# A change to a kernel

A Trainium2 kernel in Tile for eight cores. Each change is traced through the code before it is run; then its result is given, and at the end why.

## The inputs

From the reference program:

~~~python
D_MODEL = 1024
BATCH = 1
SEQ = 512
DEPTH = 2
HEAD_DIM = 64
N_SLOTS = 8
DILATED_GROUPS = ((128, 1), (512, 4), (2048, 16))
N_GROUPS = len(DILATED_GROUPS)
HALF_SPAN = 64
BLK = 64
ATT_WIDTH = N_SLOTS * HEAD_DIM
QKV_WIDTH = N_GROUPS * 3 * ATT_WIDTH
ALIBI_MAX = 8.0
POOL_WINDOWS = (2, 4, 8, 16)
POOL_GROUP = 128
POOL_WIDTH = len(POOL_WINDOWS) * POOL_GROUP
IN_WIDTH = QKV_WIDTH + POOL_WIDTH + 2 * D_MODEL
D_FF = -(-8 * D_MODEL // (3 * 256)) * 256
ALPHA = (2 * DEPTH) ** 0.25
BETA = (8 * DEPTH) ** -0.25
LN_EPS = 1e-5
N_MOD = 6
kernel_name = "hybrid_dilated_attn_pool_deepnorm_adaln"
_drawn_inputs = setup_float32
def setup_float32(seed: int = 0) -> dict:
    key = jax.random.key(0)
    ks = jax.random.split(key, 20)
    f32 = jnp.float32
    nrm = lambda k, shape, s: jax.random.normal(k, shape, f32) * s
    L = DEPTH
    return {
        "x": nrm(ks[0], (BATCH, SEQ, D_MODEL), 1.0),
        "c": nrm(ks[1], (BATCH, D_MODEL), 1.0),
        "w_ada": nrm(ks[2], (L, D_MODEL, N_MOD * D_MODEL), 0.2 * D_MODEL ** -0.5),
        "b_ada": nrm(ks[3], (L, N_MOD * D_MODEL), 0.01),
        "w_in": nrm(ks[4], (L, D_MODEL, IN_WIDTH), D_MODEL ** -0.5),
        "w_pool_mix": nrm(ks[5], (L, len(POOL_WINDOWS), POOL_GROUP, POOL_GROUP), POOL_GROUP ** -0.5),
        "pool_scale": 1.0 + nrm(ks[6], (L, POOL_WIDTH), 0.1),
        "w_att_out": nrm(ks[7], (L, ATT_WIDTH, D_MODEL), ATT_WIDTH ** -0.5),
        "w_pool_out": nrm(ks[8], (L, POOL_WIDTH, D_MODEL), POOL_WIDTH ** -0.5),
        "w_o": nrm(ks[9], (L, D_MODEL, D_MODEL), BETA * D_MODEL ** -0.5),
        "ln1_g": 1.0 + nrm(ks[10], (L, D_MODEL), 0.05),
        "ln1_b": nrm(ks[11], (L, D_MODEL), 0.02),
        "w_ffn_in": nrm(ks[12], (L, D_MODEL, 2 * D_FF), D_MODEL ** -0.5),
        "w_ffn_out": nrm(ks[13], (L, D_FF, D_MODEL), BETA * D_FF ** -0.5),
        "ln2_g": 1.0 + nrm(ks[14], (L, D_MODEL), 0.05),
        "ln2_b": nrm(ks[15], (L, D_MODEL), 0.02),
    }
def setup_float32(seed=0):
    import zlib
    import numpy as np
    out = dict(_drawn_inputs(seed))
    spreads = {}
    factors = {'b_ada': 6.908}
    for name, (base, spread) in spreads.items():
        noise = np.random.default_rng([zlib.crc32(name.encode()), seed]).standard_normal(out[name].shape)
        drawn = base * np.exp(spread * noise) if base else spread * noise
        out[name] = __import__('jax').numpy.asarray(drawn.astype(out[name].dtype))
    for name, factor in factors.items():
        out[name] = (out[name] * factor).astype(out[name].dtype)
    return out
def setup_inputs():
    return {k: jnp.asarray(v).astype(jnp.bfloat16) for k, v in setup_float32(0).items()}
~~~

## The kernel

This version passes the check below. Parts that the changes do not touch are left out, as marked.

~~~python
# ... lines 1 to 4 stand in the diff
import concourse.tile as tile
from concourse import mybir
BF = mybir.dt.bfloat16
F32 = mybir.dt.float32
ALU = mybir.AluOpType
AF = mybir.ActivationFunctionType
AX = mybir.AxisListType
ET = mybir.EngineType
GROUPS = [list(range(8))]
L = 2
D = 1024
# ... lines 16 to 19 left out
SET_EXP = "exp_and_others"
SET_LN = "natural_log_exp_and_others"
# ... lines 22 to 30 left out
def _tables():
    l1 = np.arange(128)
# ... lines 33 to 35 left out
    for ph in range(4):
# ... lines 37 to 44 left out
        for i, (a, pk) in enumerate(nat):
# ... lines 46 to 74 left out
def kernel(tc, ins, outs):
# ... lines 76 to 82 left out
    eye_d = nc.inline_tensor(eye_np, name="eye")
    pid = nc.sync.partition_id()
    V, A, G, T = nc.vector, nc.scalar, nc.gpsimd, nc.tensor
    with contextlib.ExitStack() as stack:
        stack.enter_context(tc.manual_schedule())
        cst = stack.enter_context(tc.sbuf_pool(name="cst", bufs=1))
        wts = stack.enter_context(tc.sbuf_pool(name="wts", bufs=2))
        act = stack.enter_context(tc.sbuf_pool(name="act", bufs=1))
        rot = stack.enter_context(tc.sbuf_pool(name="rot", bufs=2))
        psp = stack.enter_context(tc.psum_pool(name="psp", bufs=8))
        def ps(name, shape=(128, 512), dt=F32):
            return psp.tile(list(shape), dt, name=name, tag="ps")
        rows = cst.tile([128, 2, 128], BF, name="rows")
        V.memset(rows[:], 0.0)
# ... lines 97 to 112 stand in the diff
        w_in, wap, wpo, mix, w_o, w_fi, w_fo = [], [], [], [], [], [], []
        def w_in_view(l):
            v = ins["w_in"][l].rearrange("(k p) n -> p k n", p=128)
            return v, v[:, :, 0:4608].rearrange("p k (g j n) -> p k g j n", g=3, j=3)
        QK = ((0, 0, 0), (64, 1, 0), (128, 0, 1), (192, 1, 1), (256, 2, 0), (320, 2, 1))
        def load_qk(l, which):
            v, qkv = w_in_view(l)
            if len(w_in) == l:
                w_in.append(wts.tile([128, 8, 896], BF, name=f"w_in{l}", tag="w_in"))
            t = w_in[l]
            for lo, g, j in which:
                nc.sync.dma_start(out=t[:, :, lo : lo + 64], in_=qkv[:, :, g, j, bass.ds(pid * 64, 64)])
        def load_v(l):
            v, qkv = w_in_view(l)
            t = w_in[l]
            nc.sync.dma_start(out=t[:, :, 384:448], in_=qkv[:, :, 0, 2, bass.ds(pid * 64, 64)])
            nc.sync.dma_start(out=t[:, :, 448:512], in_=v[:, :, bass.ds(pid * 64 + 4608, 64)])
            for lo, g in ((512, 1), (576, 2)):
                nc.sync.dma_start(out=t[:, :, lo : lo + 64], in_=qkv[:, :, g, 2, bass.ds(pid * 64, 64)])
        def load_gates(l):
            v, qkv = w_in_view(l)
            t = w_in[l]
            for a in range(2):
                for i in range(2):
                    nc.sync.dma_start(
                        out=t[:, 4 * i : 4 * i + 4, 640 + a * 128 : 768 + a * 128],
                        in_=v[:, 4 * i : 4 * i + 4, bass.ds(pid * 128 + (5120 + 1024 * a), 128)],
                    )
        def load_mid(l):
            t = wts.tile([128, 8, 128], BF, name=f"wap{l}", tag="wap")
            nc.sync.dma_start(out=t[0:64, :, :], in_=ins["w_att_out"][l].rearrange("(r p) n -> p r n", p=64)[:, :, bass.ds(pid * 128, 128)])
            wap.append(t)
            t = wts.tile([128, 4, 128], BF, name=f"wpo{l}", tag="wpo")
            nc.sync.dma_start(out=t[:], in_=ins["w_pool_out"][l].rearrange("(g p) n -> p g n", p=128)[:, :, bass.ds(pid * 128, 128)])
            wpo.append(t)
            t = wts.tile([128, 4, 128], BF, name=f"mix{l}", tag="mix")
            nc.sync.dma_start(out=t[:], in_=ins["w_pool_mix"][l].rearrange("g c d -> c g d"))
            mix.append(t)
            t = wts.tile([128, D], BF, name=f"w_o{l}", tag="w_o")
            nc.sync.dma_start(out=t[:], in_=ins["w_o"][l])
            w_o.append(t)
        def load_ffn(l):
# ... lines 155 to 165 left out
            w_fo.append(t)
        ngate = [0]
        def dma_gate(src):
            t = cst.tile([1, 16], src.dtype, name=f"gate{ngate[0]}")
            ngate[0] += 1
            nc.sync.dma_start(out=t[:], in_=src)
        load_qk(0, QK[0:3])
# ... lines 173 to 178 stand in the diff
        V.memset(mean_w[:], 1.0 / D)
        mean_f = cst.tile([128, 128], F32, name="mean_f")
        V.memset(mean_f[:], 1.0 / D)
        mvs = []
        for h in range(2):
            t = cst.tile([128, 32], BF, name=f"mv{h}")
# ... lines 185 to 188 left out
        G.memset(wcol[:], 0.0)
        qk01 = [act.tile([128, 640], BF, name=f"{n}01") for n in ("q", "k")]
        qk2 = [act.tile([128, 512], BF, name=f"{n}2") for n in ("q", "k")]
        for t in qk01:
            V.memset(t[:, 0:16], 0.0)
            V.memset(t[:, 528:544], 0.0)
# ... lines 195 to 212 stand in the diff
            for j in range(8 * n):
                T.matmul(p[:, j : j + 1], ada[l][:, (8 * lo + j) * 128 : (8 * lo + j + 1) * 128], scb[:], start=True, stop=True)
            mine = cst.tile([128, 8 * n], F32, name=f"pmm{l}{lo}")
            V.tensor_copy(mine[:], p[:, 0 : 8 * n])
            return mine
        def mod_gather(l, lo, n, mine):
            every = cst.tile([128, 8, 8 * n], F32, name=f"pme{l}{lo}")
            with tc.collective(replica_groups=GROUPS, shared_outs=[every[:]], sems=1) as cc:
                inc = cc.remote_dma_broadcast_einops(every[:], mine[:], remote_sem=cc.sems[0], repeat="R p f -> S p R f")
                cc.wait_inc(cc.sems[0], inc, acquire=[every[:]])
            return every
        def mod_finish(l, lo, n, every):
            tot = cst.tile([128, 8 * n], F32, name=f"pmt{l}{lo}")
            V.tensor_reduce(out=tot[:], in_=every[:].rearrange("p r f -> p f r"), axis=AX.X, op=ALU.add)
            for m in range(lo, lo + n):
                one = 1.0 if m in (1, 2, 4, 5) else 0.0
                V.scalar_tensor_tensor(
# ... lines 230 to 235 stand in the diff
                self.cm = tc.collective(replica_groups=GROUPS, shared_outs=[t[:] for t in dsts], sems=2)
                self.cc = self.cm.__enter__()
            def go(self, h, src, **pattern):
                d = self.dsts[h][:]
                inc = self.cc.remote_dma_broadcast_einops(d, src, remote_sem=self.cc.sems[h], **pattern)
# ... lines 241 to 256 left out
        class Prep:
            def __init__(self, name, i, g, b, s1=None, s0=None):
                self.i, self.double = i, s1 is not None
                if self.double:
                    gs = cst.tile([128, 8], F32, name=f"gs{i}")
# ... lines 262 to 267 stand in the diff
                    ag = cst.tile([128, 8], F32, name=f"ag{i}")
                    V.tensor_scalar(out=ag[:], in0=g, scalar1=ALPHA, scalar2=None, op0=ALU.mult)
# ... lines 270 to 276 stand in the diff
        class Boundary:
            def __init__(self, name, h, prep):
                self.name, self.h, self.p = name, h, prep
            def sums(self, xres, rcv):
                yps = ps(f"y_{self.name}", (128, 8, 32))
                T.matmul(yps[:], eye[:], xres[:], start=True, stop=False, **kw)
                for r in range(8):
                    T.matmul(yps[:], eye[:], rcv[:, r, :].rearrange("p (m t) -> p m t", m=8), start=False, stop=r == 7, **kw)
                y = self.y = rot.tile([128, 8, 2, 32], BF, name="ysq")
                A.activation(out=y[:, :, 0, :], in_=yps[:], func=AF.Copy)
                V.tensor_tensor(out=y[:, :, 1, :], in0=y[:, :, 0, :], in1=y[:, :, 0, :], op=ALU.mult)
                self.yg = rot.tile([128, 8, 32], BF, name="yg")
# ... lines 289 to 340 stand in the diff
            def bc(self, t):
                return t[:].unsqueeze(1).to_broadcast([128, 8, 32])
            def output(self, out_view=None):
                q = ps(f"q_{self.name}", (128, 8, 32))
                for k in range(8):
                    T.matmul(q[:, k, :], self.p.rowst[:, k, :], mvs[self.h][:], start=True, stop=True)
                if not self.p.double:
# ... lines 348 to 356 left out
            def residual(self):
                mb = self.small("mb", BF)
                V.tensor_copy(mb[:], self.ms[:])
                cen = rot.tile([128, 8, 32], BF, name="cen")
                V.tensor_tensor(out=cen[:], in0=self.y[:, :, 0, :], in1=self.bc(mb), op=ALU.subtract)
                V.tensor_tensor(out=cen[:], in0=cen[:], in1=self.bc(self.rb), op=ALU.mult)
                V.tensor_tensor(out=cen[:], in0=cen[:], in1=self.p.ag[:], op=ALU.mult)
                x = rot.tile([128, 8, 32], BF, name=f"xres{self.h}")
                V.tensor_tensor(out=x[:], in0=cen[:], in1=self.p.ab[:], op=ALU.add)
                return x
# ... lines 367 to 370 left out
        def h_tiles(name):
            return [act.tile([128, 8, 256], BF, name=f"hT{h}_{name}", tag=f"hT{h}") for h in range(2)]
        tx = ps("tx", (128, 8, 64), BF)
        for k in range(8):
            T.transpose(tx[:, k, :], xin[:, k * 128 : (k + 1) * 128], eye[0:64, 0:64])
# ... lines 376 to 381 stand in the diff
            T.matmul(est[:], mean_w[:], ey[:, k, :, :], start=k == 0, stop=k == 7)
        pmm = mod_partial(0, 0, 2)
# ... lines 384 to 389 stand in the diff
        V.scalar_tensor_tensor(out=ev[:], in0=est[:, 1, :], scalar=EPS, in1=emsq[:], op0=ALU.add, op1=ALU.subtract)
        A.activation(out=er[:], in_=ev[:], func=AF.Ln)
        A.activation(out=erb[:], in_=er[:], func=AF.Exp, scale=-0.5)
        A.preload_act_table_set(SET_EXP)
        ez = act.tile([128, 8, 64], BF, name="ez")
        V.tensor_tensor(out=ez[:], in0=ey[:, :, 0, :], in1=est[:, 0, :].unsqueeze(1).to_broadcast([128, 8, 64]), op=ALU.subtract)
        V.tensor_tensor(out=ez[:], in0=ez[:], in1=erb[:].unsqueeze(1).to_broadcast([128, 8, 64]), op=ALU.mult)
        mod_finish(0, 0, 2, every)
        hT = h_tiles("l0")
        ex = Exchange(hT)
        xres = []
        for h in range(2):
            t = slice(32 * h, 32 * h + 32)
            w = rot.tile([128, 8, 32], BF, name="w")
            V.tensor_tensor(out=w[:], in0=ez[:, :, t], in1=mod[:, 0, 1, :].unsqueeze(2).to_broadcast([128, 8, 32]), op=ALU.mult)
            hh = rot.tile([128, 8, 32], BF, name="hown")
            V.tensor_tensor(out=hh[:], in0=w[:], in1=mod[:, 0, 0, :].unsqueeze(2).to_broadcast([128, 8, 32]), op=ALU.add)
            ex.go(h, flat(hh), **GATHER)
        ex.close()
        for h in range(2):
            x = rot.tile([128, 8, 32], BF, name=f"xres{h}")
# ... lines 411 to 426 stand in the diff
        colB = cst.tile([128, 128], F32, name="colB")
        V.tensor_copy(colB[:], tB[:])
        lnv = colB[:, 0:64].rearrange("p (i l k) -> p i l k", i=4, l=2)
        bnds = [(lnv[:, 0, 0, :], lnv[:, 1, 0, :]), (lnv[:, 2, 0, :], lnv[:, 3, 0, :]), (lnv[:, 0, 1, :], lnv[:, 1, 1, :])]
        prod = cst.tile([128, 3, 5, 8], F32, name="prod")
        for i, (g, b) in enumerate(bnds):
            V.tensor_copy(prod[:, i, 0, :], g)
            V.tensor_copy(prod[:, i, 1, :], b)
            for j, (x0, x1) in enumerate(((g, g), (g, b), (b, b))):
# ... lines 436 to 445 stand in the diff
            s = cst.tile([128, 4, 8, 128], BF, name=f"stat{i}", tag="stat", bufs=2)
            for j in range(4):
                G.tensor_copy(s[:, j, :, :], stat_cols[i][:, j, :].unsqueeze(2).to_broadcast([128, 8, 128]))
            stat.append(s)
        def make_cols(i):
            g, b = bnds[i]
# ... lines 452 to 461 left out
            V.tensor_scalar(out=cols[:, 2, :], in0=prod[:, i, 2, :], scalar1=h2[:], scalar2=sc2, op0=ALU.subtract, op1=ALU.mult)
            gb = cst.tile([128, 8], F32, name=f"gb{i}")
            V.tensor_scalar(out=gb[:], in0=prod[:, i, 3, :], scalar1=K(3), scalar2=sc2, op0=ALU.subtract, op1=ALU.mult)
            gk = cst.tile([128, 8], F32, name=f"gk{i}")
# ... lines 466 to 495 stand in the diff
                self.kc = act.tile([64, 8, 4, 16], BF, name=f"kc{l}", tag="kc")
                self.vT0 = act.tile([128, 8, 4, 16], BF, name=f"vT0{l}", tag="vT0")
                self.vT1 = act.tile([128, 4, 8, 16], BF, name=f"vT1{l}", tag="vT1")
# ... lines 499 to 501 left out
            def inproj(self, h, b):
# ... lines 503 to 507 left out
                pv = p[:].rearrange("p (r e j) -> p r e j", r=8, e=2)
                phase = lambda t: t.rearrange("p (e r j) -> p r e j", e=2, r=8)
                f2 = slice(2 * h, 2 * h + 2)
                if b == 0:
                    A.activation(out=phase(qk01[0][:, 16 + 256 * h : 272 + 256 * h]), in_=pv, func=AF.Copy)
                elif b == 1:
                    V.tensor_copy(phase(qk01[1][:, 16 + 256 * h : 272 + 256 * h]), pv)
                    A.activation(out=self.kc[:, :, f2, :], in_=pv[0:64], func=AF.Copy)
                elif b == 2:
                    A.activation(out=phase(qk2[0][64:128, 256 * h : 256 * h + 256]), in_=pv[0:64], func=AF.Copy)
                    V.tensor_copy(phase(qk2[1][64:128, 256 * h : 256 * h + 256]), pv[64:128])
# ... lines 519 to 538 stand in the diff
                            q01[0:64, n0 + 32 * s : n0 + 32 * s + 32],
                            k01[0:64, 32 * s : 32 * s + 512].rearrange("d (p w) -> d p w", p=4)[:, :, 0:64],
                            start=True, stop=True,
# ... lines 542 to 562 stand in the diff
            def scores(self, half):
                l = self.l
                q01, k01 = qk01
                q2, k2 = qk2
                pA, pB = ps(f"tA{l}{half}"), ps(f"tB{l}{half}")
                phs = (2 * half, 2 * half + 1)
# ... lines 569 to 586 left out
                for i, ph in enumerate(phs):
                    n0, m0 = 16 + 128 * ph, 128 * ph
# ... lines 589 to 620 left out
            def pooling(self):
# ... lines 622 to 635 left out
            def values(self, half):
# ... lines 637 to 639 left out
                first = set()
# ... lines 641 to 644 left out
                for g in (1, 2):
                    for dst in (po, pz):
                        for i in range(2):
                            ph = 2 * half + i
# ... lines 649 to 664 left out
            def pool_weights(self):
                l = self.l
                pmx = ps(f"pmx{l}", (128, 4, 128), BF)
                for g in range(4):
                    T.transpose(pmx[:, g, :], mix[l][:, g, :], eye[:])
                mixs = rot.tile([128, 4, 128], BF, name="mixs", bufs=1)
                V.tensor_tensor(
                    out=mixs[:], in0=pmx[:], in1=colB[:, 64 + 4 * l : 68 + 4 * l].unsqueeze(2).to_broadcast([128, 4, 128]), op=ALU.mult
                )
                self.mixs = mixs
# ... lines 675 to 700 left out
        def partial(name, terms, part, lo=0, hi=4):
            for i in range(lo, hi):
# ... lines 703 to 707 left out
                dst = part[:, :, 2 * i : 2 * i + 2, :].rearrange("p s m t -> p m s t")
                src = p[:].rearrange("p (m s t) -> p m s t", m=2, s=8)
                if i % 2 == 0:
                    A.activation(out=dst, in_=src, func=AF.Copy)
                else:
                    V.tensor_copy(dst, src)
        def part_tiles(name):
            return [act.tile([128, 8, 8, 32], BF, name=f"{name}{h}", tag=f"part{h}") for h in range(2)]
        def rcv_tiles(name):
# ... lines 717 to 723 stand in the diff
            for a in range(2):
                p = ps(f"f{l}{h}{i}{a}", (128, 256))
                for k in range(8):
                    T.matmul(p[0:n, :], w_fi[l][:, k, a, 128 * i : 128 * i + n], hv[:, :, k, :], start=k == 0, stop=k == 7)
                pp.append(p)
                if a == 0:
                    t = rot.tile([128, 256], BF, name="ft")
# ... lines 731 to 738 stand in the diff
        def ffn_terms(l, hid):
            def term(i):
# ... lines 741 to 874 stand in the diff
                pend = bds[1]
        fall = [wts.tile([32, 8, D], BF, name=f"fall{h}", tag=("w_in", "w_fi")[h], bufs=(2, 1)[h]) for h in range(2)]
        ov = out[0].rearrange("(r j f) d -> j f r d", r=8, f=4)
        ex = Exchange(fall)
        def finish(h, o):
            to = ps(f"to{h}", (32, D), BF)
            for k in range(8):
                T.transpose(to[:, 128 * k : 128 * k + 128], o[:, k, :], eye[:])
            fin = act.tile([32, D], BF, name=f"fin{h}", tag=f"hT{h}")
            A.activation(out=fin[:], in_=to[:], func=AF.Copy)
# ... lines 885 to 891 stand in the diff
        finish(1, bds[1].output())
        ex.close()
~~~

## The check

Each version is built for the chip and then run in the instruction-level simulator with its race detector on. The run must end, and the outputs must be finite and agree with the reference within bounds. A version can fail by a data race, a semaphore race, a deadlock, NaN or inf, wrong values, a read of memory that it has not written, or a refusal by the build. The simulator fills memory that was never written with NaN and refuses most reads of bytes that still belong to an earlier tile. Tile gives a tile its slot at its first write; tiles of one tag take their slots in the order in which the code first writes them, while other ready work may be reordered; a deadlock over slots is found when the kernel is built.

## Change 1, to the kernel above

~~~diff
--- before.py
+++ after.py
@@ -1,4 +1,5 @@
 import contextlib
+import itertools
 import numpy as np
 import ml_dtypes
 import concourse.bass as bass
@@ -97,16 +98,17 @@
         A.preload_act_table_set(SET_EXP)
         eye = cst.tile([128, 128], BF, name="eye")
         A.dma_start(out=eye[:], in_=eye_d[:, :])
-        nc.sync.dma_start(out=rows[0:1, 0, :], in_=ins["c"][:, :])
         xin = act.tile([64, D], BF, name="xin")
         A.dma_start(out=xin[:], in_=ins["x"][0])
-        nc.sync.dma_start(out=rows[32:128, 0, :], in_=ins["b_ada"].rearrange("l (m p) -> (l m) p", p=128))
         def load_ada(l, ms):
             t = ada[l]
             for m in ms:
                 nc.sync.dma_start(out=t[:, m * D : (m + 1) * D], in_=ins["w_ada"][l][:, m * D : (m + 1) * D])
         ada = [wts.tile([128, 6 * D], BF, name=f"ada{l}", tag="ada", bufs=1) for l in range(1)]
+        ccol = cst.tile([128, 1], BF, name="ccol")
+        nc.sync.dma_start(out=ccol[:], in_=ins["c"].rearrange("o p -> p o"))
         load_ada(0, (0, 1))
+        nc.sync.dma_start(out=rows[32:128, 0, :], in_=ins["b_ada"].rearrange("l (m p) -> (l m) p", p=128))
         for i, nm in enumerate(("ln1_g", "ln1_b", "ln2_g", "ln2_b")):
             G.dma_start(out=rows[i * 16 : i * 16 + 16, 1, :], in_=ins[nm].rearrange("l (k p) -> (l k) p", p=128))
         G.dma_start(out=rows[64:72, 1, :], in_=ins["pool_scale"].rearrange("l (g p) -> (l g) p", p=128))
@@ -173,6 +175,9 @@
         tsd = act.tile([128, 1280], BF, name="tsd", tag="apR0")
         ttd = act.tile([128, 512], BF, name="ttd", tag="apR1")
         slp = cst.tile([128, 3], F32, name="slp")
+        warm_src = cst.tile([128, 512], BF, name="warm_src")
+        G.memset(warm_src[:], 0.0)
+        uid = itertools.count()
         ones = cst.tile([128, 128], BF, name="ones")
         V.memset(ones[:], 1.0)
         mean_w = cst.tile([128, 128], BF, name="mean_w")
@@ -195,18 +200,14 @@
         dms = [act.tile([128, 160], BF, name=f"dm{i}") for i in range(4)]
         for t in dms:
             G.memset(t[:], 0.0)
-        tA = ps("tA", (128, 128), BF)
-        T.transpose(tA[:], rows[:, 0, :], eye[:])
-        colA = cst.tile([128, 128], F32, name="colA")
-        V.tensor_copy(colA[:], tA[:])
-        bada = colA[:, 32:128].rearrange("p (l m k) -> p l m k", l=2, m=6)
         th = cst.tile([128, 1], F32, name="th")
-        A.activation(out=th[:], in_=colA[:, 0:1], func=AF.Tanh, scale=0.5)
+        A.activation(out=th[:], in_=ccol[:], func=AF.Tanh, scale=0.5)
         sc = cst.tile([128, 1], F32, name="sc")
-        V.scalar_tensor_tensor(out=sc[:], in0=th[:], scalar=1.0, in1=colA[:, 0:1], op0=ALU.add, op1=ALU.mult)
+        V.scalar_tensor_tensor(out=sc[:], in0=th[:], scalar=1.0, in1=ccol[:], op0=ALU.add, op1=ALU.mult)
         scb = cst.tile([128, 1], BF, name="scb")
         V.tensor_scalar(out=scb[:], in0=sc[:], scalar1=0.5, scalar2=None, op0=ALU.mult)
-        A.preload_act_table_set(SET_LN)
+        colA = cst.tile([128, 128], F32, name="colA")
+        bada = colA[:, 32:128].rearrange("p (l m k) -> p l m k", l=2, m=6)
         mod = cst.tile([128, L, 6, 8], F32, name="mod")
         def mod_partial(l, lo, n):
             p = ps(f"pm{l}{lo}")
@@ -230,6 +231,10 @@
                     out=mod[:, l, m, :], in0=tot[:, (m - lo) * 8 : (m - lo) * 8 + 8], scalar=one, in1=bada[:, l, m, :], op0=ALU.add, op1=ALU.add
                 )
         kw = dict(skip_group_check=True)
+        def warm(n):
+            p = ps(f"warm{next(uid)}")
+            for _ in range(n):
+                T.matmul(p[:], eye[:], warm_src[:], start=True, stop=True)
         class Exchange:
             def __init__(self, dsts):
                 self.dsts = dsts
@@ -262,6 +267,8 @@
                     V.tensor_tensor(out=gs[:], in0=g, in1=s1, op=ALU.mult)
                     bs = cst.tile([128, 8], F32, name=f"bs{i}")
                     V.tensor_tensor(out=bs[:], in0=b, in1=s1, op=ALU.mult)
+                    V.scalar_tensor_tensor(out=bs[:], in0=s1, scalar=kk[:, i, 1:2], in1=bs[:], op0=ALU.mult, op1=ALU.subtract)
+                    V.tensor_scalar(out=bs[:], in0=bs[:], scalar1=-1.0, scalar2=None, op0=ALU.mult)
                     self.rowst = make_rows(name, [gs[:], bs[:], s1])
                     self.ge = expand(f"ge{name}", gs[:], "ge")
                     self.sh = expand(f"sh{name}", s0, "sh")
@@ -270,7 +277,7 @@
                     ab = cst.tile([128, 8], F32, name=f"ab{i}")
                     V.tensor_scalar(out=ab[:], in0=b, scalar1=ALPHA, scalar2=None, op0=ALU.mult)
                     self.ag, self.ab = expand(f"age{i}", ag[:], "age"), expand(f"abe{i}", ab[:], "abe")
-                    self.stat, self.c4, self.k1 = stat[i], c4[:, i : i + 1], kk[:, i, 1:2]
+                    self.stat, self.c4 = stat[i], c4[:, i : i + 1]
                 else:
                     self.rowst = make_rows(name, [g, b])
                     self.ge = expand(f"ge{name}", g, "ge")
@@ -289,52 +296,48 @@
                 V.tensor_tensor(out=self.yg[:], in0=y[:, :, 0, :], in1=self.p.ge[:], op=ALU.mult)
             def stats(self):
                 st = self.st = ps(f"st_{self.name}", (128, 6, 32))
-                y = self.y
+                y, sw = self.y, self.p.double and self.p.stat
+                first = True
+                for i in range(3 if self.p.double else 0):
+                    for k in range(8):
+                        T.matmul(st[:, 2 + i, :], sw[:, i, k, :], y[:, k, 0, :], start=first, stop=k == 7, **kw)
+                        first = False
                 for k in range(8):
-                    T.matmul(st[:, 0:2, :], mean_w[:], y[:, k, :, :], start=k == 0, stop=k == 7, **kw)
+                    T.matmul(st[:, 0:2, :], mean_w[:], y[:, k, :, :], start=first, stop=k == 7, **kw)
+                    first = False
                 if self.p.double:
-                    sw = self.p.stat
                     for k in range(8):
                         T.matmul(st[:, 5, :], sw[:, 3, k, :], y[:, k, 1, :], start=False, stop=k == 7, **kw)
-                    for i in (2, 0, 1):
-                        for k in range(8):
-                            T.matmul(st[:, 2 + i, :], sw[:, i, k, :], y[:, k, 0, :], start=False, stop=k == 7, **kw)
             def small(self, n, dt=F32):
                 return rot.tile([128, 32], dt, name=n)
             def chain(self):
                 st, mv = self.st, mvs[self.h]
-                ms, msq = self.small("ms"), self.small("msq")
+                ms, msq, v1, l1, r = (self.small(n) for n in ("ms", "msq", "v1", "l1", "r"))
+                rb = self.rb = self.small("rb", BF)
                 A.activation(out=msq[:], in_=st[:, 0, :], func=AF.Square)
                 A.activation(out=ms[:], in_=st[:, 0, :], func=AF.Copy)
-                v1 = self.small("v1")
                 V.scalar_tensor_tensor(out=v1[:], in0=st[:, 1, :], scalar=EPS, in1=msq[:], op0=ALU.add, op1=ALU.subtract)
-                l1 = self.small("l1")
+                if self.p.double:
+                    mp, c2, an, u = (self.small(n) for n in ("mp", "c2", "an", "u1"))
+                    A.activation(out=c2[:], in_=st[:, 2, :], func=AF.Square)
                 A.activation(out=l1[:], in_=v1[:], func=AF.Ln)
-                r = self.small("r")
                 A.activation(out=r[:], in_=l1[:], func=AF.Exp, scale=-0.5)
+                A.activation(out=rb[:], in_=l1[:], func=AF.Exp, scale=-0.5)
                 if self.p.double:
-                    mp, cs, c2, an = (self.small(n) for n in ("mp", "cs", "c2", "an"))
-                    V.tensor_copy(cs[:], st[:, 2, :])
                     V.tensor_tensor(out=mp[:], in0=st[:, 4, :], in1=ms[:], op=ALU.mult)
-                    V.tensor_tensor(out=c2[:], in0=cs[:], in1=cs[:], op=ALU.mult)
                     V.tensor_tensor(out=mp[:], in0=mp[:], in1=c2[:], op=ALU.add)
                     V.tensor_tensor(out=an[:], in0=st[:, 5, :], in1=mp[:], op=ALU.subtract)
-                    u = self.small("u1")
                     V.tensor_tensor(out=u[:], in0=r[:], in1=an[:], op=ALU.mult)
                     V.scalar_tensor_tensor(out=mv[0:1, :], in0=ms[0:1, :], scalar=-1.0, in1=r[0:1, :], op0=ALU.mult, op1=ALU.mult)
                     V.tensor_tensor(out=u[:], in0=st[:, 3, :], in1=u[:], op=ALU.add)
-                    m2 = self.small("m2")
-                    V.tensor_tensor(out=m2[64:65, :], in0=cs[64:65, :], in1=r[64:65, :], op=ALU.mult)
+                    V.scalar_tensor_tensor(out=mv[64:65, :], in0=st[64:65, 2, :], scalar=-1.0, in1=r[64:65, :], op0=ALU.mult, op1=ALU.mult)
                     V.tensor_tensor(out=u[:], in0=u[:], in1=r[:], op=ALU.mult)
-                    V.tensor_scalar(out=mv[64:65, :], in0=m2[64:65, :], scalar1=self.p.k1[64:65, :], scalar2=-1.0, op0=ALU.add, op1=ALU.mult)
                     l2 = self.small("l2")
                     A.activation(out=l2[:], in_=u[:], func=AF.Ln, bias=self.p.c4)
                     self.r2 = self.small("r2", BF)
                     A.activation(out=self.r2[:], in_=l2[:], func=AF.Exp, scale=-0.5)
                 else:
                     V.scalar_tensor_tensor(out=mv[0:1, :], in0=ms[0:1, :], scalar=-1.0, in1=r[0:1, :], op0=ALU.mult, op1=ALU.mult)
-                self.rb = self.small("rb", BF)
-                V.tensor_copy(self.rb[:], r[:])
                 self.ms = ms
                 self.v = rot.tile([128, 8, 32], BF, name="v")
                 V.tensor_tensor(out=self.v[:], in0=self.yg[:], in1=self.bc(self.rb), op=ALU.mult)
@@ -376,6 +379,7 @@
         txv = tx[:].rearrange("p k (j f) -> p k f j", f=4)
         ey = act.tile([128, 8, 2, 64], BF, name="ey")
         A.activation(out=ey[:, :, 0, :].rearrange("p k (f j) -> p k f j", f=4), in_=txv, func=AF.Copy)
+        A.preload_act_table_set(SET_LN)
         V.tensor_tensor(out=ey[:, :, 1, :], in0=ey[:, :, 0, :], in1=ey[:, :, 0, :], op=ALU.mult)
         est = ps("est", (128, 2, 64))
         for k in range(8):
@@ -384,6 +388,10 @@
         dma_gate(pmm[0:1, 0:16])
         load_qk(0, QK[3:6])
         every = mod_gather(0, 0, 2, pmm)
+        tA = ps("tA", (128, 128), BF)
+        T.transpose(tA[:], rows[:, 0, :], eye[:])
+        V.tensor_copy(colA[:], tA[:])
+        warm(10)
         emsq, ev, er = (cst.tile([128, 64], F32, name=n) for n in ("emsq", "ev", "er"))
         erb = cst.tile([128, 64], BF, name="erb")
         A.activation(out=emsq[:], in_=est[:, 0, :], func=AF.Square)
@@ -411,16 +419,36 @@
             V.tensor_scalar(out=x[:], in0=ey[:, :, 0, 32 * h : 32 * h + 32], scalar1=ALPHA, scalar2=None, op0=ALU.mult)
             xres.append(x)
         dma_gate(hh[0:1, 0, 0:16])
-        load_v(0)
-        load_gates(0)
         nc.sync.dma_start(out=slp[:], in_=slopes_d[bass.ds(pid, 1)].rearrange("o p g -> (o p) g"))
         nc.sync.dma_start(out=tsd[:], in_=ts_d[:, :])
         nc.sync.dma_start(out=ttd[:], in_=tt_d[:, :])
+        load_v(0)
+        load_gates(0)
         load_ada(0, (2, 3, 4, 5))
         poolm = cst.tile([128, 400], BF, name="poolm")
         nc.sync.dma_start(out=poolm[:], in_=pool_d[bass.ds(pid // 2, 1)].rearrange("o p g -> (o p) g"))
         load_mid(0)
         load_ffn(0)
+        biasS = cst.tile([128, 1280], BF, name="biasS")
+        biasT = cst.tile([128, 512], BF, name="biasT")
+        def make_bias():
+            for dst, src, n0 in ((biasS, tsd, 1024), (biasT, ttd, 256)):
+                for g, (a, b) in enumerate(((0, n0), (n0, n0 + 128), (n0 + 128, n0 + 256))):
+                    V.tensor_scalar(out=dst[:, a:b], in0=src[:, a:b], scalar1=slp[:, g : g + 1], scalar2=None, op0=ALU.mult)
+        c_eye = eye[:].unsqueeze(1).to_broadcast([128, 8, 128])
+        def gate_diag(l, m, name):
+            gc = cst.tile([128, 8], F32, name=f"gc_{name}")
+            V.tensor_scalar(out=gc[:], in0=mod[:, l, m, :], scalar1=0.5, scalar2=None, op0=ALU.mult)
+            dg = rot.tile([128, 8, 128], BF, name="dg", bufs=1)
+            G.tensor_tensor(out=dg[:], in0=c_eye, in1=gc[:].unsqueeze(2).to_broadcast([128, 8, 128]), op=ALU.mult)
+            return dg
+        def gate_rows(dg, name):
+            gr = rot.tile([128, D], BF, name="gr", bufs=1)
+            for i in range(2):
+                p = ps(f"gr_{name}{i}")
+                T.matmul(p[:], ones[:], dg[:, 4 * i : 4 * i + 4, :].rearrange("p k n -> p (k n)"), start=True, stop=True)
+                A.activation(out=gr[:, 512 * i : 512 * i + 512], in_=p[:], func=AF.Copy)
+            return gr
         vo = [act.tile([128, 4, 128], BF, name=f"vo{g}") for g in range(3)]
         tB = ps("tB", (128, 128), BF)
         T.transpose(tB[:], rows[:, 1, :], eye[:])
@@ -436,10 +464,7 @@
                 V.tensor_tensor(out=prod[:, i, 2 + j, :], in0=x0, in1=x1, op=ALU.mult)
         psum5 = cst.tile([128, 15], F32, name="psum5")
         V.tensor_reduce(out=psum5[:], in_=prod[:].rearrange("p i j k -> p (i j) k"), axis=AX.X, op=ALU.add)
-        pk = ps("pk")
-        T.matmul(pk[:, 0:15], mean_f[:], psum5[:], start=True, stop=True)
         kk = cst.tile([128, 3, 5], F32, name="kk")
-        V.tensor_copy(kk[:].rearrange("p i j -> p (i j)"), pk[:, 0:15])
         c4 = cst.tile([128, 3], F32, name="c4")
         stat, stat_cols = [], []
         def make_stat(i):
@@ -466,30 +491,14 @@
             V.tensor_scalar(out=gk[:], in0=cols[:, 0, :], scalar1=K(1), scalar2=2.0, op0=ALU.mult, op1=ALU.mult)
             V.tensor_tensor(out=cols[:, 1, :], in0=gb[:], in1=gk[:], op=ALU.subtract)
             stat_cols.append(cols)
-        for i in range(3):
-            make_cols(i)
-        make_stat(0)
-        make_stat(1)
-        biasS = cst.tile([128, 1280], BF, name="biasS")
-        biasT = cst.tile([128, 512], BF, name="biasT")
-        def make_bias():
-            for dst, src, n0 in ((biasS, tsd, 1024), (biasT, ttd, 256)):
-                for g, (a, b) in enumerate(((0, n0), (n0, n0 + 128), (n0 + 128, n0 + 256))):
-                    V.tensor_scalar(out=dst[:, a:b], in0=src[:, a:b], scalar1=slp[:, g : g + 1], scalar2=None, op0=ALU.mult)
-        c_eye = eye[:].unsqueeze(1).to_broadcast([128, 8, 128])
-        def gate_diag(l, m, name):
-            gc = cst.tile([128, 8], F32, name=f"gc_{name}")
-            V.tensor_scalar(out=gc[:], in0=mod[:, l, m, :], scalar1=0.5, scalar2=None, op0=ALU.mult)
-            dg = rot.tile([128, 8, 128], BF, name="dg", bufs=1)
-            G.tensor_tensor(out=dg[:], in0=c_eye, in1=gc[:].unsqueeze(2).to_broadcast([128, 8, 128]), op=ALU.mult)
-            return dg
-        def gate_rows(dg, name):
-            gr = rot.tile([128, D], BF, name="gr", bufs=1)
-            for i in range(2):
-                p = ps(f"gr_{name}{i}")
-                T.matmul(p[:], ones[:], dg[:, 4 * i : 4 * i + 4, :].rearrange("p k n -> p (k n)"), start=True, stop=True)
-                A.activation(out=gr[:, 512 * i : 512 * i + 512], in_=p[:], func=AF.Copy)
-            return gr
+        def ln_consts():
+            pk = ps("pk")
+            T.matmul(pk[:, 0:15], mean_f[:], psum5[:], start=True, stop=True)
+            V.tensor_copy(kk[:].rearrange("p i j -> p (i j)"), pk[:, 0:15])
+            for i in range(3):
+                make_cols(i)
+            make_stat(0)
+            make_stat(1)
         class Layer:
             def __init__(self, l):
                 self.l = l
@@ -519,20 +528,32 @@
                 elif b == 3:
                     A.activation(out=self.vT0[:, :, f2, :], in_=pv, func=AF.Copy)
                 elif b == 4:
-                    V.tensor_copy(self.vT1[:, f2, :, :].rearrange("p e r j -> p r e j"), pv)
+                    A.activation(out=self.vT1[:, f2, :, :].rearrange("p e r j -> p r e j"), in_=pv, func=AF.Copy)
                 else:
                     A.activation(out=self.gts[:, b - 5, 256 * h : 256 * h + 256], in_=p[:], func=AF.Tanh, scale=0.5)
-            def maxima(self, half):
-                l = self.l
+            def maxima_b(self, half):
                 q01, k01 = qk01
                 q2, k2 = qk2
                 if half == 0:
                     self.mx = rot.tile([128, 4], F32, name="mx")
-                mx = self.mx
-                pA, pB = ps(f"sA{l}{half}"), ps(f"sB{l}{half}")
+                pB = ps(f"sB{self.l}{half}")
+                for i in range(2):
+                    n0, m0 = 16 + 128 * (2 * half + i), 128 * (2 * half + i)
+                    T.matmul(pB[:, 256 * i : 256 * i + 128], q01[64:128, n0 : n0 + 128], k01[64:128, n0 : n0 + 128], start=True, stop=True)
+                    T.matmul(pB[:, 256 * i + 128 : 256 * i + 256], q2[64:128, m0 : m0 + 128], k2[64:128, m0 : m0 + 128], start=True, stop=True)
                 for i in range(2):
                     ph = 2 * half + i
-                    n0 = 16 + 128 * ph
+                    junk = rot.tile([128, 256], BF, name="junk")
+                    V.tensor_tensor_reduce(
+                        out=junk[:], in0=pB[:, 256 * i : 256 * i + 256], in1=biasS[:, 1024:1280], scale=1.0,
+                        scalar=-3e38, op0=ALU.add, op1=ALU.max, accum_out=self.mx[:, ph : ph + 1],
+                    )
+            def maxima_a(self, half):
+                q01, k01 = qk01
+                mx = self.mx
+                pA = ps(f"sA{self.l}{half}")
+                for i in range(2):
+                    n0 = 16 + 128 * (2 * half + i)
                     for s in range(4):
                         T.matmul(
                             pA[32 * s : 32 * s + 32, 256 * i : 256 * i + 256],
@@ -542,21 +563,13 @@
                         )
                 for i in range(2):
                     ph = 2 * half + i
-                    n0 = 16 + 128 * ph
-                    m0 = 128 * ph
-                    T.matmul(pB[:, 256 * i : 256 * i + 128], q01[64:128, n0 : n0 + 128], k01[64:128, n0 : n0 + 128], start=True, stop=True)
-                    T.matmul(pB[:, 256 * i + 128 : 256 * i + 256], q2[64:128, m0 : m0 + 128], k2[64:128, m0 : m0 + 128], start=True, stop=True)
+                    junk = rot.tile([128, 256], BF, name="junk")
+                    V.tensor_tensor_reduce(
+                        out=junk[:], in0=pA[:, 256 * i : 256 * i + 256], in1=biasS[:, 256 * ph : 256 * ph + 256], scale=1.0,
+                        scalar=mx[:, ph : ph + 1], op0=ALU.add, op1=ALU.max, accum_out=mx[:, ph : ph + 1],
+                    )
                 for i in range(2):
                     ph = 2 * half + i
-                    junk = rot.tile([128, 512], BF, name="junk", bufs=1)
-                    V.tensor_tensor_reduce(
-                        out=junk[:, 0:256], in0=pA[:, 256 * i : 256 * i + 256], in1=biasS[:, 256 * ph : 256 * ph + 256], scale=1.0,
-                        scalar=-3e38, op0=ALU.add, op1=ALU.max, accum_out=mx[:, ph : ph + 1],
-                    )
-                    V.tensor_tensor_reduce(
-                        out=junk[:, 256:512], in0=pB[:, 256 * i : 256 * i + 256], in1=biasS[:, 1024:1280], scale=1.0,
-                        scalar=mx[:, ph : ph + 1], op0=ALU.add, op1=ALU.max, accum_out=mx[:, ph : ph + 1],
-                    )
                     V.tensor_scalar(
                         out=dms[ph][:, 16:144], in0=eye[:], scalar1=mx[:, ph : ph + 1], scalar2=-1.0, op0=ALU.mult, op1=ALU.mult
                     )
@@ -717,7 +730,7 @@
             return [act.tile([128, 8, 256], BF, name=f"{name}{h}", tag=f"rcv{h}") for h in range(2)]
         def flat4(t):
             return t[:].rearrange("p s m t -> p (s m t)")
-        def ffn_tile(l, h, i, hid, part=None):
+        def ffn_tile(l, h, i, hid, between=None):
             n = 96 if i == 2 else 128
             hv = hT[h][:].rearrange("p r (k t) -> p r k t", k=8)
             pp = []
@@ -731,8 +744,8 @@
                     A.activation(out=t[0:n, :], in_=p[0:n, :], func=AF.Tanh, scale=0.5)
                     uu = rot.tile([128, 256], BF, name="fu")
                     V.scalar_tensor_tensor(out=uu[0:n, :], in0=t[0:n, :], scalar=1.0, in1=p[0:n, :], op0=ALU.add, op1=ALU.mult)
-                    if part is not None:
-                        part()
+                    if between is not None:
+                        between()
             hd = act.tile([128, 256], BF, name=f"hid{l}{h}{i}", tag=f"hid{h}{i}")
             V.tensor_tensor(out=hd[0:n, :], in0=uu[0:n, :], in1=pp[1][0:n, :], op=ALU.mult)
             hid.append(hd)
@@ -741,134 +754,154 @@
                 n = 96 if i == 2 else 128
                 return (lambda m: w_fo[l][0:n, i, 128 * m : 128 * m + 128]), hid[i][0:n, :]
             return [term(i) for i in range(3)]
+        def loads(*fns):
+            for f in fns:
+                f()
         pend = None
         for l in range(L):
             lay = Layer(l)
-            for b in (0, 1):
-                lay.inproj(0, b)
-            if pend is not None:
+            if l == 0:
+                for h, b in ((0, 0), (0, 1), (0, 2)):
+                    lay.inproj(h, b)
+                ln_consts()
+                make_bias()
+                lay.maxima_b(0)
+                for h, b in ((1, 1), (1, 2), (1, 0)):
+                    lay.inproj(h, b)
+                fill = [(0, 3), (1, 3), (0, 4), (1, 4), (0, 5), (1, 5), (0, 6), (1, 6)]
+            else:
+                lay.inproj(0, 0)
+                lay.inproj(0, 1)
                 pend.sums(xres_old[1], rcv2[1])
-            lay.inproj(0, 2)
-            if pend is not None:
+                lay.inproj(0, 2)
                 pend.stats()
                 pend.chain()
-            lay.inproj(0, 3)
-            lay.inproj(0, 4)
-            if pend is not None:
+                lay.inproj(0, 3)
+                lay.inproj(0, 4)
                 hh = pend.output()
                 ex.go(1, flat(hh), **GATHER)
                 ex.close()
                 xres.append(pend.residual())
-                dma_gate(hh[0:1, 0, 0:16])
+                dma_gate(hT[1][0:1, 0, 0:16])
                 load_ffn(1)
                 make_stat(2)
-            A.preload_act_table_set(SET_EXP)
-            lay.inproj(0, 5)
-            lay.inproj(0, 6)
-            if l == 0:
-                make_bias()
-            for b in (1, 2, 0):
-                lay.inproj(1, b)
+                lay.maxima_b(0)
+                A.preload_act_table_set(SET_EXP)
+                lay.inproj(0, 5)
+                lay.inproj(0, 6)
+                for b in (1, 2, 0):
+                    lay.inproj(1, b)
+                fill = [(1, 3), (1, 4), (1, 5), (1, 6)]
+            nf = len(fill) // 4
+            filler = lambda: [lay.inproj(*fill.pop(0)) for _ in range(nf)]
+            lay.maxima_a(0)
+            lay.maxima_b(1)
+            filler()
+            lay.maxima_a(1)
+            filler()
+            lay.transposes()
+            lay.scores(0)
+            lay.pooling()
             if l == 0:
                 pmm = mod_partial(0, 2, 4)
                 every = mod_gather(0, 2, 4, pmm)
-            lay.maxima(0)
-            lay.inproj(1, 3)
-            lay.maxima(1)
-            lay.inproj(1, 4)
-            lay.transposes()
-            if l == 0:
+                ada.append(wts.tile([128, 6 * D], BF, name="ada1", tag="ada", bufs=1))
+                load_ada(1, range(3))
                 mod_finish(0, 2, 4, every)
             dg = gate_diag(l, 2, f"1{l}")
-            lay.scores(0)
-            lay.pooling()
-            lay.inproj(1, 5)
+            filler()
             lay.values(0)
             apR = [act.tile([128, 8, 256], BF, name=f"apR{l}{h}", tag=f"apR{h}") for h in range(2)]
             ex = Exchange(apR)
             ex.go(0, lay.ap[:, 0].rearrange("p r e j -> p (r e j)"), **GATHER)
             lay.scores(1)
-            lay.inproj(1, 6)
+            lay.pool_weights()
+            gr = gate_rows(dg, f"1{l}")
+            filler()
             A.preload_act_table_set(SET_LN)
-            lay.pool_weights()
             lay.values(1)
             ex.go(1, lay.ap[:, 1].rearrange("p r e j -> p (r e j)"), **GATHER)
             ex.close()
             lay.pool_weights2()
-            gr = gate_rows(dg, f"1{l}")
             V.tensor_tensor(out=w_o[l][:], in0=w_o[l][:], in1=gr[:], op=ALU.mult)
+            prep = Prep(f"1{l}", 2 * l, *bnds[2 * l], mod[:, l, 4, :], mod[:, l, 3, :])
+            dg = gate_diag(l, 5, f"2{l}")
             wo_term = lambda m: w_o[l][:, 128 * m : 128 * m + 128]
             parts, rcv = part_tiles(f"pa{l}"), rcv_tiles(f"ra{l}")
             ex = Exchange(rcv)
             mg = lay.project(0, apR[0])
             partial(f"wo{l}0", [(wo_term, mg[:])], parts[0])
             ex.go(0, flat4(parts[0]), **SCATTER)
+            if l == 0:
+                dma_gate(apR[1][0:1, 0, 0:16])
+                load_ada(1, range(3, 6))
             mg = lay.project(1, apR[1])
+            bds = [Boundary(f"1{l}{h}", h, prep) for h in range(2)]
+            bds[0].sums(xres[0], rcv[0])
             partial(f"wo{l}1", [(wo_term, mg[:])], parts[1])
             ex.go(1, flat4(parts[1]), **SCATTER)
             ex.close()
-            prep = Prep(f"1{l}", 2 * l, *bnds[2 * l], mod[:, l, 4, :], mod[:, l, 3, :])
-            dg = gate_diag(l, 5, f"2{l}")
-            bds = [Boundary(f"1{l}{h}", h, prep) for h in range(2)]
-            bds[0].sums(xres[0], rcv[0])
             bds[0].stats()
             bds[0].chain()
             hT = h_tiles(f"f{l}")
             hh = bds[0].output()
             ex = Exchange(hT)
             ex.go(0, flat(hh), **GATHER)
+            gr = gate_rows(dg, f"2{l}")
             bds[1].sums(xres[1], rcv[1])
             bds[1].stats()
             bds[1].chain()
+            if l == 0:
+                dma_gate(rcv[1][0:1, 0, 0:16])
+                load_qk(1, QK[0:3])
+                dma_gate(hT[0][0:1, 0, 0:16])
+                load_qk(1, QK[3:6])
+                load_v(1)
+                dma_gate(hT[1][0:1, 0, 0:16])
+                load_gates(1)
+                load_mid(1)
+                pmm = mod_partial(1, 0, 6)
+            hid = [[], []]
+            ffn_tile(l, 0, 0, hid[0])
             hh = bds[1].output()
             ex.go(1, flat(hh), **GATHER)
             ex.close()
             A.preload_act_table_set(SET_EXP)
-            xres = [b.residual() for b in bds]
             if l == 0:
-                dma_gate(hh[0:1, 0, 0:16])
-                ada.append(wts.tile([128, 6 * D], BF, name="ada1", tag="ada", bufs=1))
-                load_ada(1, range(6))
-                load_qk(1, QK)
-                load_v(1)
-                load_gates(1)
-                load_mid(1)
-            hid = [[], []]
-            ffn_tile(l, 0, 0, hid[0])
-            gr = gate_rows(dg, f"2{l}")
+                every = mod_gather(1, 0, 6, pmm)
+            ffn_tile(l, 0, 1, hid[0])
             for i in range(3):
                 n = 96 if i == 2 else 128
                 V.tensor_tensor(out=w_fo[l][0:n, i, :], in0=w_fo[l][0:n, i, :], in1=gr[0:n, :], op=ALU.mult)
-            ffn_tile(l, 0, 1, hid[0])
             ffn_tile(l, 0, 2, hid[0])
-            if l == 0:
-                pmm = mod_partial(1, 0, 6)
-                every = mod_gather(1, 0, 6, pmm)
+            xres = [b.residual() for b in bds]
             ffn_tile(l, 1, 0, hid[1])
             parts, rcv2 = part_tiles(f"pf{l}"), rcv_tiles(f"rf{l}")
             ex = Exchange(rcv2)
             partial(f"fo{l}0", ffn_terms(l, hid[0]), parts[0])
             ex.go(0, flat4(parts[0]), **SCATTER)
-            ffn_tile(l, 1, 1, hid[1])
             if l == 0:
                 mod_finish(1, 0, 6, every)
                 prep = Prep("20", 1, *bnds[1], mod[:, 1, 1, :], mod[:, 1, 0, :])
             else:
                 prep = Prep("21", 3, lnv[:, 2, 1, :], lnv[:, 3, 1, :])
             bds = [Boundary(f"2{l}{h}", h, prep) for h in range(2)]
-            ffn_tile(l, 1, 2, hid[1])
+            ffn_tile(l, 1, 1, hid[1])
+            ffn_tile(l, 1, 2, hid[1], lambda: bds[0].sums(xres[0], rcv2[0]))
             A.preload_act_table_set(SET_LN)
-            bds[0].sums(xres[0], rcv2[0])
-            partial(f"fo{l}1", ffn_terms(l, hid[1]), parts[1], 0, 2)
             bds[0].stats()
             bds[0].chain()
+            partial(f"fo{l}1", ffn_terms(l, hid[1]), parts[1], 0, 2)
+            if l == 0:
+                hT = h_tiles("l1")
+                hh = bds[0].output()
+            else:
+                fin_o = bds[0].output()
             partial(f"fo{l}1", ffn_terms(l, hid[1]), parts[1], 2, 4)
             ex.go(1, flat4(parts[1]), **SCATTER)
             ex.close()
             xres_old = xres
             if l == 0:
-                hT = h_tiles("l1")
-                hh = bds[0].output()
                 ex = Exchange(hT)
                 ex.go(0, flat(hh), **GATHER)
                 xres = [bds[0].residual()]
@@ -885,7 +918,7 @@
             ex.go(h, fin[:], **GATHER)
             for e, eng in enumerate((nc.sync, nc.scalar)):
                 eng.dma_start(out=ov[:, 2 * h + e], in_=fall[h][16 * e : 16 * e + 16])
-        finish(0, bds[0].output())
+        finish(0, fin_o)
         bds[1].sums(xres_old[1], rcv2[1])
         bds[1].stats()
         bds[1].chain()
~~~

### Trace

1. Hunks in order.
 - Prologue: `itertools` import; `c` goes to `ccol` [128,1] instead of a row of `rows`; the `b_ada` load follows `load_ada(0, (0, 1))`.
 - `warm_src`, `uid` and `warm(n)` (tag `ps`) appear; `tA`/`colA` and SET_LN move down.
 - `Prep` folds `kk` into `bs`; `stats` reorders matmuls in one bank; `chain` drops `cs`, `m2` and `k1`.
 - slp/tsd/ttd loads move up; `make_bias`, `gate_diag`, `gate_rows` move up; `ln_consts` wraps `pk`.
 - `vT1` copy goes to ScalarE; `maxima` splits into `maxima_b`/`maxima_a`, with `junk` [128,256].
 - `ffn_tile` gets `between`; the layer loop is reordered, with new gates on `apR[1]`, `rcv[1]`, `hT[0]` and `hT[1]`; `fin_o` is computed earlier.

2. `ccol`: who fills it before the Tanh? The old line put `ins["c"][:, :]` into `rows[0:1, 0, :]`, 128 wide, so the view is [128,1]. Its DMA precedes `th`, and Tile orders that read. Row 0 of `rows` keeps its memset zeros, and `colA[:, 0:1]` is no longer read. Closed.

3. `colA`: `bada` is only a view. `V.tensor_copy(colA[:], tA[:])` stands before `mod_finish(0, 0, 2, every)`, the first reader, and `mod_partial` does not touch it. The transpose of `rows[:, 0, :]` follows the `b_ada` load in the code. Closed.

4. `warm(10)`: ten matmuls of `eye` by `warm_src`, 512 fp32 columns, exactly one bank, each with start. `G.memset(warm_src[:], 0.0)` is earlier. No engine reads the tile, so its slot frees after the tenth matmul. `est` stays live in another slot, and two live tiles do not share a bank. Closed.

5. `stats`: does the reorder lose a partial sum? For a double boundary, i=0,k=0 has start=True, which clears the bits of the whole bank, as the Trainium skill's PSUM page says. k=1..7 accumulate into `st[:, 2, :]`. For i=1,k=0, bits of columns 96..127 are clear, so it overwrites; i=2 likewise. The mean matmuls then arrive with `first` False: columns 0..63 are clear, so they overwrite and then add. Columns 160..191 behave the same with `sw[:, 3]`. For a single boundary the range is 0 and the first mean matmul carries start. No second start occurs, so every sum survives.

6. Algebra: formerly row 64 was -(m2 + k1), multiplied by `s1`. Now `bs` = s1·k1 - b·s1, times -1, giving b·s1 - k1·s1, and row 64 is -st·r. The products agree if the row of ones multiplies `bs`; its filling is in left-out lines. `kk` is written in `ln_consts`, which runs in layer 0 before the first double `Prep`. `chain` gives VectorE one PSUM tensor per instruction: `st[64:65, 2, :]` with `r`. Closed.

7. `maxima_b(0)` in layer 0 follows `inproj(0, 0..2)` and `make_bias`. For i=0,1, n0=16,144, so it reads columns 16..271, which h=0 writes; `q2`/`k2` columns 0..255 likewise. `maxima_b(1)` reads 272..527, after the three h=1 calls. `maxima_a` reaches column 96+384+63=543, inside 640, with pads zeroed. `mx` is seeded with -3e38 in b and chained in a. The maximum is unaffected by order.

8. `fill`: layer 0 has 8 entries, nf=2; four `filler()` calls take (0,3),(1,3) / (0,4),(1,4) / (0,5),(1,5) / (0,6),(1,6). Layer 1 has 4, nf=1. `vT0`/`vT1` are complete before `transposes`, and `gts` before `project`. Nothing is popped from an empty list.

9. Rotation: residuals of "10" now follow `ffn_tile(l, 0, 2)`. `ysq`, `ms` and `rb` have two slots: boundary halves 0 and 1 use both, and the next `sums` stands after the residual calls. `dg` and `gr` with one slot: the second `gate_diag` follows `gate_rows(dg, f"1{l}")`, and the second `gr` follows the `w_o` multiply. No slot cycle.

10. Tanh in `ffn_tile(l, 0, 0, hid[0])` now precedes `A.preload_act_table_set(SET_EXP)`. Does it run on the wrong table? The Trainium skill's ScalarE page says a compiler pass places a load before an activation that needs one. That costs time, on the printed lines.

11. Reads of an exchange's target before `close`: `bds[0].sums(xres[0], rcv[0])` follows `ex.go(0, ...)` and precedes `ex.close()`. The old code already read `hT[0]` in layer 1's `inproj(0, ...)` between `go(0)` and `go(1)`. The wait inside `go` is in left-out lines, but half 0 has been sent at that point, so its data has a producer in program order.

12. The gates in layer 0 after `bds[1].chain()`. `dma_gate(rcv[1][0:1, 0, 0:16])`: `rcv[1]` was filled by `ex.go(1, flat4(parts[1]))` and closed; good. `dma_gate(hT[0][0:1, 0, 0:16])`: `hT = h_tiles(f"f{l}")` and `ex.go(0, flat(hh))` precede; good. `dma_gate(hT[1][0:1, 0, 0:16])`: who writes `hT[1]` under that name? `hT` was rebound to the new tiles `hT0_f0` and `hT1_f0`. The only writer of `hT1_f0` is `ex.go(1, flat(hh))`, and that line stands after this block, after `ffn_tile(l, 0, 0, hid[0])` and `bds[1].output()`.

13. Can anything order the read after the arrival? The gate is written earlier than `go(1)`, so dependencies run from the read to later writes, never back. The sync queue issues it after `load_v(1)`, well before VectorE and PE finish `output()` on which every core's send depends. The 32 bytes in tag `hT1` were last filled as `hT1_l0`, the layer-input tile; under the new name nothing has been written. So the read meets an earlier tile's bytes.

14. A second consequence: `Exchange(hT)` has already opened `hT[1]` as a shared output, so peers' writes are not ordered with this local read. That is a possible race; the unwritten read is there on every schedule. The layer-1 use `dma_gate(hT[1]...)` follows `ex.close()` and is sound.

15. Weighing: the PSUM reorder, maxima split, filler and rotations hold up. The certain fault is the gate on `hT[1]` ahead of the tile's only write; the unordered peer write on the same bytes ranks second. The forecast is that the run is refused at that read.

Verdict before the run: it reads memory that it has not written, or goes out of bounds (chance of passing: 8 in 100).

### Result

The version read memory that it had not written, or went out of bounds.

~~~text
concourse.bass_interp.WorkerFailure: Worker process crashed during simulation: 1 (exit code 1), 2 (exit code 1), 3 (exit code 1), 4 (exit code 1), 5 (exit code 1), 6 (exit code 1), 7 (exit code 1), 8 (exit code 1)
Worker 1 raised RuntimeError: Attempt to read data for sbuf tensor hT1_f0_1062 (id: 157) accessed memory that's potentially conflicting with
- hT1_l0_261 (line 375, id: 46)
(The other workers' errors are in this exception's `raised`, and on stderr.)
~~~

## Trying a fix

Steps 12 and 13 found this fault. The message's `hT1_f0_1062` (id 157) is the tile behind `dma_gate(hT[1][0:1, 0, 0:16])`; `hT1_l0_261` (line 375, id 46) is the earlier tile whose bytes it still holds. The repair must put the gate after the sending and `close`.

~~~diff
--- before.py
+++ after.py
@@ -858,7 +858,4 @@
                 load_qk(1, QK[3:6])
                 load_v(1)
-                dma_gate(hT[1][0:1, 0, 0:16])
-                load_gates(1)
-                load_mid(1)
                 pmm = mod_partial(1, 0, 6)
             hid = [[], []]
@@ -869,4 +866,7 @@
             A.preload_act_table_set(SET_EXP)
             if l == 0:
+                dma_gate(hT[1][0:1, 0, 0:16])
+                load_gates(1)
+                load_mid(1)
                 every = mod_gather(1, 0, 6, pmm)
             ffn_tile(l, 0, 1, hid[0])
~~~

The gate now follows `ex.go(1, flat(hh), **GATHER)` and `ex.close()`, so its read depends on the arrival in `hT1_f0`. The gates on `apR[1]`, `rcv[1]` and `hT[0]` already follow their sends. No tile or slot is added, and `mod_partial(1, 0, 6)` needs none of the moved loads. The remaining risk is a fault in the reordered layer loop that the early stop hid; the trace found none there, so a pass is likely. Chance of passing: 85 in 100.

The patched version passed the check.

The run confirms that the moved gate cures the refused read; the patched version was not run on a chip. It gives up issuing `load_gates(1)` and `load_mid(1)` ahead of `ffn_tile(l, 0, 0, hid[0])` in the code. "The repair must put the gate after the sending and `close`" asks too much: `bds[0].sums(xres[0], rcv[0])` reads a target before `ex.close()` and passes. The other hunks passed together; none was tested alone.

## Why change 1 failed

A dependency runs from an access to a later one in the code, so a read placed ahead of the write that fills its tile does not wait for that write. Before the change the gate read `hh[0:1, 0, 0:16]`, a tile that this core had already written, and stood after `ex.close()`.

On a chip (not run) the gate would only copy 32 bytes into a `gate` tile that no printed line reads. No value would be spoiled by those bytes, but the gate would no longer hold the loads back. Peers' pushes into `hT1_f0` could also meet an unordered local read. Whether that harms a result is not settled by the printed lines.

The trace in hindsight. The forecast was right, and by the right cause. Step 12 decided it, with "The only writer of `hT1_f0` is `ex.go(1, flat(hh))`"; step 13 foresaw the clash with the earlier tile.

Step 7 stands: the printed `b == 2` lines fill partitions 64 to 127 of columns 0 to 255 for h=0, which is what `maxima_b(0)` reads of `q2` and `k2`. In step 13, "well before VectorE and PE finish `output()`" is a claim about timing that no printed line settles; the fault does not need it, since the order in the code alone leaves the read ahead of the write.

The result leaves step 14's race untested, and the patched version lacks it, since the read now stands after `ex.go(1, ...)` and so can wait for the arrival, which `go` likely declares in its left-out lines. Step 6 rested on left-out lines for the row of ones, step 11 for the wait inside `go`.

To carry over. When a small DMA that reads a tile is used to delay later loads, check that the tile's write, under the name bound at that point, already stands earlier in the code; a rebinding such as `hT = h_tiles(...)` makes the old contents no substitute.
